# A change to a kernel

A Trainium2 kernel in raw Bass. Each change is traced through the code before it is run; then its result is given, and at the end why.

## The inputs

From the reference program:

~~~python
D_MODEL = 1024
BATCH = 1
SEQ = 256
DEPTH = 2
DEC_BATCH = 8
DEC_SEQ = 8
PAST_LEN = 256
PAGE_SIZE = 128
N_EVEN = (DEPTH + 1) // 2
N_ODD = DEPTH // 2
H_A = 4
DK_A = 128
DV_A = 128
CONV_A = 4
CHUNK_A = 64
QKV_A = H_A * (2 * DK_A + DV_A)
D_B = 512
CONV_B = 3
IN_EVEN = QKV_A + H_A * DV_A + 2 * H_A + 3 * D_B
CAT_EVEN = H_A * DV_A + D_B
H_C = 16
HD_C = 64
BRANCHES = ((128, 1), (512, 4), (2048, 16))
WINDOW_MAX = 2048
BAND_BLK = 128
N_GROUPS = 4
E_PER_GROUP = 8
TOP_K_IN_GROUP = 2
D_EXPERT = 256
EPS = 1e-6
kernel_name = 'hybrid_deltanet_shortconv_dilatedattn_hmoe_step'
~~~

The reference program's inputs, by name, type and shape:

~~~text
x_prompt: float32 [1, 256, 1024]
x_sample: float32 [8, 8, 1024]
state_a_ssm: float32 [1, 8, 4, 128, 128]
state_a_conv: float32 [1, 8, 3, 1536]
state_b_conv: float32 [1, 8, 2, 512]
cache_c_k: float32 [1, 8, 256, 16, 64]
cache_c_v: float32 [1, 8, 256, 16, 64]
c_prompt: float32 [1, 1024]
c_sample: float32 [8, 1024]
w_ada: float32 [2, 1024, 6144]
b_ada: float32 [2, 6144]
norm1: float32 [2, 1024]
norm2: float32 [2, 1024]
norm_f: float32 [1024]
w_in_even: float32 [1, 1024, 3592]
conv_a_w: float32 [1, 4, 1536]
a_log: float32 [1, 4]
dt_bias: float32 [1, 4]
o_gain_a: float32 [1, 128]
conv_b_w: float32 [1, 3, 512]
w_out_even: float32 [1, 1024, 1024]
w_qkv_odd: float32 [1, 1024, 3072]
w_out_odd: float32 [1, 1024, 1024]
w_router_group: float32 [2, 1024, 4]
b_router_group: float32 [2, 4]
w_router_expert: float32 [2, 1024, 32]
b_router_expert: float32 [2, 32]
w_exp_gate: float32 [2, 4, 8, 1024, 256]
w_exp_up: float32 [2, 4, 8, 1024, 256]
w_exp_down: float32 [2, 4, 8, 256, 1024]
~~~

## The kernel

This version passes the check below. Parts that the changes do not touch are left out, as marked.

~~~python
from contextlib import ExitStack
import numpy as np
import concourse.bass as bass
from concourse import mybir
F32 = mybir.dt.float32
F32R = mybir.dt.float32r
I32 = mybir.dt.int32
ALU = mybir.AluOpType
ACT = mybir.ActivationFunctionType
AX = mybir.AxisListType
P = 128
D = 1024
C = D // P
NP_, NS, NB = 256, 64, 8
LS = NS // NB
T = NP_ + NS
TT = [(0, 128), (128, 128), (256, 64)]
NCOND = 1 + NB
# ... lines 19 to 28 left out
SLOTS = 64
# ... lines 30 to 34 left out
PAIRS, QUADS = NG * NE // 2, NG * NE // 4
QS = 4 * SLOTS
# ... lines 37 to 47 left out
    same = (j // LS == i // LS)[:, :NS]
# ... lines 49 to 75 left out
def trunk_program(nc, I, O):
    at, n = {}, 0
    for k, v in constants().items():
        at[k] = (n, n + v.shape[1])
# ... lines 80 to 86 left out
    with ExitStack() as ctx:
        def sb(name, shape, dt=F32):
            return ctx.enter_context(nc.sbuf_tensor(name, shape, dt))
        def sem(name):
            return ctx.enter_context(nc.semaphore(name))
# ... lines 92 to 94 left out
        with nc.sbuf_tensor("hT", [P, C, T], F32) as hT, nc.sbuf_tensor("scratch", [P, C, T], F32) as scratch:
            pass
        with nc.sbuf_tensor("farA", [P, 2, 2, D], F32) as farA:
# ... lines 98 to 101 left out
        mod = sb("mod", [P, 2, 6, C, NCOND])
# ... lines 103 to 111 left out
        combine = [nc.dram_tensor(f"combine{l}", (2 * T, D), F32) for l in range(2)]
        tiny = sb("tiny", [P, 512])
        ARENA = 28080
        with nc.sbuf_tensor("arena", [P, ARENA], F32) as arena:
            pass
        BEFORE_PARTS = 11648
        with ExitStack() as split_parts:
            def part(name, shape, dt=F32R):
# ... lines 120 to 125 left out
        permT = sb("permT", [P, 2, T], F32R)
        with nc.sbuf_tensor("farB", [P, 2, D], F32) as farB:
            pass
        ysB = sb("ysB", [P, 2, D], F32R)
        HG_AT = 5 * D + 6 * QS + 2 * T + 2 * D
        sb("above_moe", [P, ARENA - HG_AT])
        def K(name, rows=P):
            a, b = at[name]
            return const[0:rows, a:b]
# ... lines 135 to 223 left out
        EXTRA_AT = [19008, 23104, 14912]
# ... lines 225 to 232 left out
        def ysplit(k):
            return ysA[:, k % 3, :, :] if k % 3 < 2 else ysB[:, :, :]
        def far_rows(k):
            return farA[:, k % 3, 0, :] if k % 3 < 2 else farB[:, 0, :]
        banks = ctx.enter_context(nc.psum_tensor("bank", [P, NBANK * 512], F32))
        bank = [banks[:, 512 * i:512 * i + 512] for i in range(NBANK)]
# ... lines 239 to 522 left out
        bank_full = [sem(f"bank_full{i}") for i in range(NBANK)]
# ... lines 524 to 545 left out
        slot_of, load_no, before = {}, {}, {}
# ... lines 547 to 568 left out
        unit_loaded = [sem(f"unit_loaded{i}") for i in range(R + 6)]
# ... lines 570 to 591 left out
        ld_const, ld_rowsM, ld_rows = sem("ld_const"), sem("ld_rowsM"), sem("ld_rows")
        ld_x, ld_small, ld_router1 = sem("ld_x"), sem("ld_small"), sem("ld_router1")
        ld_states, ld_amask = sem("ld_states"), sem("ld_amask")
        sent = sem("sent")
        ktok_sent = sem("ktok_sent")
        NROWSM, NROWS, NSMALL = 6, 4, 8
        half_used = sem("half_used")
        vstep, astep, pstep = sem("vstep"), sem("astep"), sem("pstep")
        y_sent = sem("y_sent")
        dve_results, act_results, pool_results = sem("dve_results"), sem("act_results"), sem("pool_results")
# ... lines 602 to 651 left out
        def result(who, name, ins):
            s, order = ORDER[who]
            assert order[name] == made[who], (who, name, order[name], made[who])
# ... lines 655 to 677 left out
        PASS = ("perm", "gathered", "even", "odd", "slot_gate", "gate_taken", "gate_up", "silu", "hid", "turned", "hidT",
                "down", "y_hi", "y_lo", "turned_perm", "permT", "spread", "tmp", "added", "squared", "paired", "summed", "scaled", "y_turned")
        moe = {k: sem(f"moe_{k}") for k in PASS}
        more = [{k: sem(f"more{l}_{k}") for k in PASS + ("next",) + tuple(f"twin{i}" for i in range(NX))} for l in range(2)]
# ... lines 682 to 688 stand in the diff
            for u in range(24):
                unit_tile[ada_unit(l, u)] = tile_of["row", l, u // 2 * 2]
            for b in range(NB):
                unit_tile[cache_unit("K", b)] = tile_of["K", b, 1]
# ... lines 693 to 699 left out
        def wait_slot(sp, n):
            l = 1 if n >= unit_of["moe1"] else 0
            if slot_of[n] >= R and n >= unit_of["moe0"] and (before[n] is None or before[n] < unit_of["moe1"] <= n) \
                    and (l == 0 or slot_of[n] // 2 != 4):
                if l == 0:
                    after(sp, "dve", ("cat",))
                    if slot_of[n] // 2 == NX - 1:
                        full(sp, tile_of["out0"] + C - 1)
                else:
                    after(sp, "dve", ("sout", NB - 1))
                    after(sp, "act", ("aout", NB - 1))
# ... lines 711 to 713 left out
            for l, name in enumerate(("in", "qkv")):
                if 0 <= n - unit_of[name] < SPLIT_UNITS[l]:
                    after(sp, "dve", ("lo", l, 2 * (n - unit_of[name]) + 1))
                    return
            if n in unit_tile:
                full(sp, unit_tile[n])
# ... lines 720 to 722 left out
            sp.wait_ge(moe["gate_up" if j < 2 else "down"], PAIRS * l + k + 1)
# ... lines 724 to 728 left out
        def ada_half(n):
            l, u = divmod(n, 24)
            half, a = u % 2, 256 * (u - u % 2)
            return I["w_ada"][l].rearrange("(c p) n -> p c n", p=P)[:, NCG * half:NCG * half + NCG, a:a + 512]
# ... lines 733 to 748 left out
        def load_router(eng, l, s):
            for dst, src in ((wr[l][:, :, 0:4], I["w_router_group"][l].rearrange("(c p) n -> p c n", p=P)),
                             (wr[l][:, :, 4:36], I["w_router_expert"][l].rearrange("(c p) n -> p c n", p=P)),
                             (br[l][:, 0:4], I["b_router_group"][l:l + 1].to_broadcast([P, 4])),
                             (br[l][:, 4:36], I["b_router_expert"][l:l + 1].to_broadcast([P, 32]))):
# ... lines 754 to 767 stand in the diff
            AUX_ORDER += [("spread", q - 1, m) for m in range(C) if q] + [("perm", 2 * q), ("perm", 2 * q + 1)]
        AUX_ORDER += [("spread", QUADS - 1, m) for m in range(C)]
        def aux_bank(*at):
            return bank[AUX_BANKS[AUX_ORDER.index(at) % len(AUX_BANKS)]]
# ... lines 772 to 780 left out
        def _(sp):
            def load(n, src, width=256):
                wait_slot(sp, n)
                sp.dma_start(slot(n, width), src).then_inc(unit_loaded[slot_of[n]], 16)
            def load_experts(l):
                base = unit_of[f"moe{l}"]
                for x in range(3 * PAIRS):
                    k, j = USER[x]
                    for w, (view, e) in enumerate(expert_parts(k)[2 * j:2 * j + 2]):
                        n = base + 2 * x + w
                        wait_slot(sp, n)
                        sp.dma_start(place_of(n), view[NG * NE * l + e])\
                          .then_inc(unit_loaded[slot_of[n]], 16)
                after(sp, "dve", f"flag{l}")
                S = more[l]
                def load_pair(k):
                    for j, (view, e) in enumerate(expert_parts(k)):
                        sp.dma_start(spare_twin(l, k, j // 2)[:, j % 2, :], view[NG * NE * l + e])\
                          .then_inc(S[f"twin{(3 * k + j // 2) % NX}"], 16)
                v = sp.value_load(flag[:, :], min_val=0, max_val=1)
                with sp.If(v >= 1):
                    sp.wait_ge(moe["down"], PAIRS * (l + 1))
                    for k in range(PAIRS):
                        if k >= 2:
                            sp.wait_ge(S["down"], k - 1)
                        load_pair(k)
                    with sp.Fori(1, PASSES - 1) as i:
                        for k in range(PAIRS):
                            sp.wait_ge(S["down"], PAIRS * i + (k - 1))
                            load_pair(k)
                    sp.wait_ge(S["down"], PAIRS * (PASSES - 1))
            for dst, src in ((rowsM0[0:2], I["norm1"]), (rowsM0[2:4], I["norm2"]),
                             (rowsM0[4:5], I["norm_f"].rearrange("(a d) -> a d", a=1)),
                             (rowsM0[5:17], I["b_ada"].rearrange("l (j d) -> (l j) d", d=D)),
                             (rowsM0[17:18], I["c_prompt"]), (rowsM0[18:26], I["c_sample"])):
                sp.dma_start(dst, src).then_inc(ld_rowsM, 16)
            for l in range(2):
                if l == 0:
                    for u in range(HEAD_UNITS):
                        load(ada_unit(0, u), ada_half(u), 512)
                    for u in range(14):
                        load(unit_of["in"] + u, wide(I["w_in_even"][0], 256 * u if u < 8 else 256 * u + 8))
                    for n in range(HEAD_UNITS, HEAD_UNITS + 24):
                        load(ada_unit(0, n), ada_half(n), 512)
# ... lines 825 to 830 stand in the diff
                        load(cache_unit("K", b), I["cache_c_k"][0, b].rearrange("(p a) h d -> p a (h d)", a=2), D)
                        for u in (HEAD_UNITS + 2 * b, HEAD_UNITS + 2 * b + 1):
                            load(ada_unit(1, u), ada_half(24 + u), 512)
                        load(cache_unit("V", b), I["cache_c_v"][0, b].rearrange("(p a) h d -> p a (h d)", a=2), D)
# ... lines 835 to 837 left out
            for i in (1, 3, 5):
                after(sp, "dve", ("yt", i))
                n = TT[i // 2][1]
                sp.dma_start(y_out(i), ytok[0:n, i // 2, 512:1024]).then_inc(y_sent, 16)
            sp.wait_ge(y_sent, 16 * 6)
        @block.gpsimd
        def _(pool):
            pool_steps = [0]
            def link(ins):
                pool_steps[0] += 1
                ins.then_inc(pstep, 1)
                pool.wait_ge(pstep, pool_steps[0])
            def norm_samples(tag):
                l, j = int(tag[0]), 0 if tag[1] == "1" else 3
                hs, xs = [x[:, :, NP_:T].rearrange("p c (b t) -> p c b t", b=NB) for x in (hT, xT)]
                of_token = rstd[:, NP_:T].rearrange("p (b t) -> p b t", b=NB).unsqueeze(1).to_broadcast([P, C, NB, LS])
                of_row = gainA[:, :, 1:NCOND].unsqueeze(3).to_broadcast([P, C, NB, LS])
                if tag == "01":
                    after(pool, "dve", f"rs{tag}")
                    part = tiny[:, :].rearrange("p (c b t) -> p c b t", c=C, b=NB)
                    link(pool.tensor_tensor(part, xs, of_token, ALU.mult))
                    after(pool, "dve", f"gain{tag}")
                    for i in range(4):
                        of = slice(2 * i, 2 * i + 2)
                        link(pool.tensor_tensor(hs[:, of], part[:, of], of_row[:, of], ALU.mult))
                        result("pool", f"hs{tag}_{i}", pool.tensor_tensor(
                            hs[:, of], hs[:, of], mod[:, l, j, of, 1:NCOND].unsqueeze(3).to_broadcast([P, 2, NB, LS]), ALU.add))
                    return
                else:
                    after(pool, "dve", f"gain{tag}")
                    link(pool.tensor_tensor(hs, xs, of_row, ALU.mult))
                    after(pool, "dve", f"rs{tag}")
                    link(pool.tensor_tensor(hs, hs, of_token, ALU.mult))
                result("pool", f"hs{tag}", pool.tensor_tensor(
                    hs, hs, mod[:, l, j, :, 1:NCOND].unsqueeze(3).to_broadcast([P, C, NB, LS]), ALU.add))
# ... lines 873 to 886 left out
            pool.dma_start(dtb[:, 0, :], I["dt_bias"][0:1].to_broadcast([P, 4])).then_inc(ld_small, 16)
            pool.dma_start(dtb[:, 1, :], I["a_log"][0:1].to_broadcast([P, 4])).then_inc(ld_small, 16)
            with nc.allow_non_contiguous_dma(reason="a column of 128 gains"):
                pool.dma_start(colsO[:, :], I["o_gain_a"].rearrange("a p -> p a")).then_inc(ld_small, 16)
            load_router(pool, 0, ld_small)
            for l in range(2):
                pool.dma_start(combine[l].ap().rearrange("(a p) d -> p a d", p=P),
                               I["amasks"][:, NACONST:NACONST + D].unsqueeze(1).to_broadcast([P, 2 * T // P, D]))\
                    .then_inc(zeroed, 16)
            def first_pass(l):
                for k in range(FAR):
                    pool.wait_ge(moe["gate_taken"], QUADS * l + k // 2 + 1)
                    pool.wait_ge(moe["y_hi"], PAIRS * l + k + 1)
                    pool.wait_ge(moe["y_lo"], PAIRS * l + k + 1)
                    pool.indirect_dma_start(combine[l].ap(), bass.IndirectOffsetOnAxis(rows_of[:, k:k + 1], 0),
                                            far_rows(k), None, bounds_check=2 * T - 1,
                                            oob_is_err=False).then_inc(scattered[k % 3], 16)
                for b in range(3):
                    pool.wait_ge(scattered[b], 16 * SCATTERS[b] * (l + 1))
                pool.wait_ge(moe["gate_up"], PAIRS * l + FAR)
                for t in range(2):
# ... lines 908 to 924 stand in the diff
            pool.tensor_copy(s27[:, :, 0:3], ext[:, :, EP - 3:EP])
            for m in range(12):
                ins = pool.tensor_copy(s27[:, m, 3:27].rearrange("p (b j) -> p b j", b=NB), exts[:, m, :, ES - 3:ES])
# ... lines 928 to 939 left out
            for h in range(H):
                pool.tensor_copy(kq[:, h, :, 0:LS], samples(cT[:, 4 + h, NP_:T]))
                ins = pool.tensor_copy(kq[:, h, :, LS:2 * LS], samples(qd[:, h, NP_:T]))
# ... lines 943 to 965 left out
            for e in range(2):
                for r in range(2):
                    cells = qz[64 * e:64 * e + 64, :, 4 * r:4 * r + 4, 16 * r + 8 * e:16 * r + 8 * e + LS]
                    ins = pool.tensor_copy(cells, qkvT[64 * e:64 * e + 64, 4 * r:4 * r + 4, NP_:T]
# ... lines 970 to 972 left out
            result("pool", "qz", pool.tensor_copy(KT[:, :, 256:T], qkvT[:, 8:16, NP_:T]))
# ... lines 974 to 992 left out
        def _(pe):
            def I_(n):
                return K("ident")[0:n, 0:n]
# ... lines 996 to 1006 left out
            def project_split(l, m, k):
                claim(pe, k)
                for c in range(C):
# ... lines 1010 to 1014 left out
                    at = 256 * (c % (C // 2)) + P * (m % 2)
# ... lines 1016 to 1032 left out
            def token_squares(out, c, first, last):
                for t, (a, n) in enumerate(TT):
                    ins = pe.matmul(out[0:n, t:t + 1], scratch[:, c, a:a + n], K("mean"), start=(first and t == 0),
                                    stop=last, skip_group_check=(t > 0))
                return ins
# ... lines 1038 to 1336 left out
            def router(l):
# ... lines 1338 to 1372 left out
                for t, (a, n) in enumerate(TT):
                    for t2 in range(t + 1):
                        n2 = TT[t2][1]
                        m = K("one", n2).to_broadcast([n2, n]) if t2 < t else K("upto", n)[:, 0:n]
                        for r in copies(n):
                            pe.matmul(B(k)[r, 32 * t:32 * t + 32], m, chosen[0:n2, t2, :], start=(t2 == 0), stop=(t2 == t))
                for t, (a, n) in enumerate(TT):
                    ins = pe.matmul(B(k)[:, 96:128], K("one", n).to_broadcast([n, P]), chosen[0:n, t, :], start=(t == 0), stop=(t == 2))
                filled(ins, k)
                keep_warm(tile_of[f"rt{l}"], 3)
            def first_pass(l):
                def gather(q, j):
                    if q or j >= 2:
                        pe.wait_ge(moe["odd" if j % 2 else "even"], 2 * QUADS * l + 2 * q + j // 2)
                    for c in (2 * j, 2 * j + 1):
                        out = bank[5 + j % 2][:, QS * (c % 2):QS * (c % 2) + QS]
# ... lines 1389 to 1429 left out
                def turn(k):
                    pe.wait_ge(moe["hid"], PAIRS * l + k + 1)
                    for f in range(2):
                        ins = pe.transpose(bank[GU_BANKS[k % 2]][:, P * f:P * f + P], hid[:, P * f:P * f + P], I_(P))
                    ins.then_inc(moe["turned"], 1)
                def down(k):
                    x, loaded = expert_twin(l, k, 2)
                    for s, n in loaded:
                        pe.wait_ge(s, n)
                    pe.wait_ge(moe["hidT"], PAIRS * l + k + 1)
# ... lines 1440 to 1451 stand in the diff
                    for t, (a, n) in enumerate(TT):
                        ins = pe.transpose(bank[AUX_BANKS[1 + h]][:, a:a + n],
# ... lines 1454 to 1473 stand in the diff
                        for x in range(2):
                            ins = pe.matmul(bank[AUX_BANKS[m % len(AUX_BANKS)]][:, 0:T],
                                            ysplit(FAR + h)[:, x, P * m:P * m + P], permT[:, h, :],
# ... lines 1477 to 1482 left out
                for k in range(PAIRS):
# ... lines 1484 to 1493 left out
                            slot_gates(q)
                    if k == FAR - 1:
                        for h in range(2):
# ... lines 1497 to 1512 stand in the diff
                        pe.transpose(bank[(5, 2)[t] + m // 4][:, P * (m % 4):P * (m % 4) + P],
                                     yT[:, m, P * t:P * t + P], I_(P))
                for m in range(C):
                    spread(m)
                    if m >= 4 and m % 2 == 0:
                        squares_sum(m // 2 - 2)
                    if l == 1 and m >= 2:
                        turn_y(m - 2)
# ... lines 1521 to 1527 stand in the diff
                        b = aux_bank("spread", QUADS - 1, C - 2 + m // 4)
                        ins = pe.transpose(b[0:NS, P * (m % 4):P * (m % 4) + P], yT[:, m, NP_:T], I_(P))
                    ins.then_inc(S["y_turned"], 1)
            def expert_pass(S, l, i):
                def aux(what, *at):
                    x = AUX_ORDER.index((what, *at))
                    if x >= len(AUX_BANKS):
                        was, *old = AUX_ORDER[x - len(AUX_BANKS)]
                        if was == "spread":
                            pe.wait_ge(S["added"], 8 * QUADS * i + 8 * old[0] + old[1] + 1)
                        else:
                            pe.wait_ge(S["permT"], PAIRS * i + old[0] + 1)
                    return bank[AUX_BANKS[x % len(AUX_BANKS)]]
                def gather(q, j):
                    if q or j >= 2:
                        pe.wait_ge(S["odd" if j % 2 else "even"], 2 * QUADS * i + 2 * q + j // 2)
                    for c in (2 * j, 2 * j + 1):
                        out = bank[5 + j % 2][:, QS * (c % 2):QS * (c % 2) + QS]
# ... lines 1546 to 1577 left out
                def turn(k):
                    pe.wait_ge(S["hid"], PAIRS * i + k + 1)
                    for f in range(2):
                        ins = pe.transpose(bank[0][:, P * f:P * f + P], hid[:, P * f:P * f + P], I_(P))
                    ins.then_inc(S["turned"], 1)
                def down(k):
# ... lines 1584 to 1586 left out
                    if k:
                        pe.wait_ge(S["y_lo"], PAIRS * i + k)
                    for f in range(2):
                        for d in range(2):
                            for w in range(2):
                                rows = slice(SLOTS * w, SLOTS * w + SLOTS)
                                ins = pe.matmul(bank[2 + d][rows, :], hidT[:, P * f + SLOTS * w:P * f + SLOTS * w + SLOTS],
                                                x[:, w, D * f + 512 * d:D * f + 512 * d + 512], start=(f == 0), stop=(f == 1))
                    ins.then_inc(S["down"], 1)
# ... lines 1596 to 1600 left out
                def spread(q, m):
                    if m == 0:
                        pe.wait_ge(S["y_lo"], PAIRS * i + 2 * q + 2)
                        pe.wait_ge(S["permT"], PAIRS * i + 2 * q + 2)
# ... lines 1605 to 1662 left out
        def _(act):
            steps = [0]
            def link(ins):
                steps[0] += 1
                ins.then_inc(astep, 1)
                act.wait_ge(astep, steps[0])
# ... lines 1669 to 1677 left out
            def copy(dst, src):
                return act.activation(dst, src, ACT.Copy)
# ... lines 1680 to 1734 left out
                k = tile_of["row", l, u]
# ... lines 1736 to 1819 left out
                        k = tile_of["P", i[0], t]
# ... lines 1821 to 1836 left out
            def mixer1():
                for m in range(24):
                    k = tile_of["qkv"] + m
                    full(act, k)
                    result("act", ("qkv", m), copy(qkvT[:, m, :], B(k)[:, 0:T]))
                    if m + NH < 24:
                        split_half(1, m + NH)
                for i in range(6):
# ... lines 1845 to 1848 left out
                    result("act", ("ktok", i), copy(dst[:, 512 * (i % 2):512 * (i % 2) + 512], B(k)[0:n, :]))
                for what, *i in steps_of("mixer1", "act"):
# ... lines 1851 to 1862 left out
                    elif what == "apT":
                        k = tile_of["T", n]
# ... lines 1865 to 1867 left out
                        result("act", step, copy(pT, B2(k).rearrange("p (e j) -> p e j", e=2)[:, :, 0:384]))
                    elif what == "aout":
                        k = tile_of["O", n]
                        full(act, k)
                        result("act", step, copy(attnT[:, n, 0:NP_], B(k)[:, 0:NP_]))
                    elif what == "kt":
                        k = tile_of["K", n, i[1]]
                        full(act, k)
                        result("act", step, copy(KT[:, 4 * i[1]:4 * i[1] + 4, 0:256],
# ... lines 1877 to 1880 left out
                    elif what == "spT":
                        k = tile_of["Ts", n]
                        full(act, k)
                        copy(pTS[:, 0:256], B(k)[:, 0:256])
                        result("act", step, copy(pTS[0:NS, 256:384], B(k)[0:NS, 256:384]))
            def first_pass(l):
                def take_gathered(q, j):
# ... lines 1888 to 1890 left out
                    copy(hg[:, q % 2, 2 * j:2 * j + 2, :].rearrange("p c s -> p (c s)"), bank[5][:, :]).then_inc(moe["even"], 1)
# ... lines 1892 to 1898 left out
                for k in range(PAIRS):
# ... lines 1900 to 1902 left out
                        take_gathered(q, j)
                    act.wait_ge(moe["turned"], PAIRS * l + k + 1)
                    copy(hidT, bank[GU_BANKS[k % 2]][:, 0:256]).then_inc(moe["hidT"], 1)
                    if k == FAR - 1:
# ... lines 1907 to 1914 stand in the diff
                        copy(ysplit(k)[:, 0, :], banks[:, 1024:2048]).then_inc(moe["y_hi"], 1)
                last_squares(moe, l, l, C * l)
            def last_squares(S, l, i, added):
                act.activation(spare[:, :], K("one"), ACT.Sqrt)
                for m in range(C):
                    act.wait_ge(S["added"], added + m + 1)
                    act.activation(scratch[:, m, :], xT[:, m, :], ACT.Square).then_inc(S["squared"], 1)
                    if l == 1:
                        act.activation(yT[:, m, :], xT[:, m, :], ACT.Copy, scale=cols[:, m, 4:5]).then_inc(S["scaled"], 1)
            def expert_pass(S, l, i):
                def take_gathered(q, j):
# ... lines 1926 to 1928 left out
                    copy(hg[:, q % 2, 2 * j:2 * j + 2, :].rearrange("p c s -> p (c s)"), bank[5][:, :]).then_inc(S["even"], 1)
                for j in (0, 2):
                    take_gathered(0, j)
                for q in range(QUADS):
                    for h in range(2):
# ... lines 1934 to 1939 left out
                        copy(hidT, bank[0][:, 0:256]).then_inc(S["hidT"], 1)
                        if h == 1:
                            for j in range(2):
                                act.wait_ge(S["turned_perm"], PAIRS * i + 2 * q + j + 1)
                                copy(permT[:, j, :], aux_bank("perm", 2 * q + j)[:, 0:T]).then_inc(S["permT"], 1)
                        act.wait_ge(S["down"], PAIRS * i + k + 1)
                        copy(ysplit(k)[:, 0, :], banks[:, 1024:2048]).then_inc(S["y_hi"], 1)
                last_squares(S, l, i, 8 * QUADS * i + 8 * (QUADS - 1))
                act.wait_ge(S["summed"], i + 1)
                if l == 1:
                    act.wait_ge(S["y_turned"], i + 1)
            def experts(l):
                k = tile_of[f"lg{l}"]
                full(act, k)
                copy(logits[:, 0:T], B(k)[0:36, 0:T])
                result("act", f"lg{l}", copy(logits[:, T:], B(k)[0:36, NP_:T]))
                for i in range(6):
                    k = tile_of[f"ht{l}"] + i
                    full(act, k)
                    result("act", (f"ht{l}", i), copy(token_part(htokh[:, :, :], i), by_eighth(B(k)[:, :])))
# ... lines 1960 to 1969 left out
            for what, *i in steps_of("head", "act"):
                if what == "cond":
                    after(act, "dve", ("cols", 0))
                    result("act", ("cond",), act.activation(condT[:, :, 0:NCOND], cols[:, :, 17:26], ACT.Silu))
# ... lines 1974 to 1980 left out
            for l in range(2):
                if l:
                    act.wait_ge(moe["summed"], 1)
# ... lines 1984 to 1990 left out
            act.wait_ge(moe["summed"], 2)
# ... lines 1992 to 2001 left out
        def _(dve):
            steps = [0]
            def link(ins):
                steps[0] += 1
                ins.then_inc(vstep, 1)
                dve.wait_ge(vstep, steps[0])
            def mul(out, a, b):
                return dve.tensor_tensor(out, a, b, ALU.mult)
            def add(out, a, b):
                return dve.tensor_tensor(out, a, b, ALU.add)
            def stt(out, a, s, b, op0, op1, **kw):
                return dve.scalar_tensor_tensor(out, a, s, b, op0, op1, **kw)
# ... lines 2014 to 2189 left out
                        k = tile_of["at", t]
# ... lines 2191 to 2289 left out
                        k = tile_of["S", n]
# ... lines 2291 to 2328 left out
            def router(l):
# ... lines 2330 to 2350 left out
                result("dve", f"rm{l}", dve.tensor_tensor(v3(48, 4), lg4, b3(gmax, 4), ALU.subtract))
                prod = rt[:, 100:196].rearrange("p (t g e) -> p t g e", t=3, g=NG)
                for t in range(3):
                    ins = mul(prod[:, t], small[:, t, 4:36].rearrange("p (g e) -> p g e", g=NG), b3(onehot[:, t, :], NE))
# ... lines 2355 to 2360 left out
                link(stt(el, oh1, NEG, el, ALU.mult, ALU.add))
                link(first_of(oh2, el, m2, tmp8, topv, 8))
                result("dve", f"rt2{l}", dve.tensor_tensor(rt[:, 300:303], m2, m1, ALU.subtract))
                both = v3(320, 8)
                link(add(both, oh1, oh2))
                for t in range(3):
                    ins = mul(chosen[:, t, :].rearrange("p (g e) -> p g e", g=NG),
                              both[:, t, :].unsqueeze(1).to_broadcast([P, NG, NE]), b3(onehot[:, t, :], NE))
# ... lines 2369 to 2373 left out
                stt(rank, B(k)[:, 0:96].rearrange("p (t n) -> p t n", t=3), 1000.0, chosen, ALU.add, ALU.mult)
# ... lines 2375 to 2377 left out
            def low_part(l, i):
                after(dve, "act", (f"ht{l}", i))
                k = tile_of[f"ht{l}"] + i
                rows, low = (slice(0, P), htokl) if i < 4 else (slice(NS, P), htokh)
                result("dve", (f"hk{l}", i), dve.tensor_tensor(
                    token_part(low[rows], i), by_eighth(B(k)[rows, :]),
                    token_part(htokh[rows], i).bitcast(F32), ALU.subtract))
            def router_gates(l):
# ... lines 2386 to 2390 left out
                link(mul(number, both, b3(K("row"), 8)))
                link(stt(number, oh2, float(T), number, ALU.mult, ALU.add))
                for t in range(3):
                    mul(gates[:, t, NG * NE:].rearrange("p (g e) -> p g e", g=NG),
                        number[:, t, :].unsqueeze(1).to_broadcast([P, NG, NE]), b3(onehot[:, t, :], NE))
# ... lines 2396 to 2398 left out
                link(mul(w1, w1, psum_))
                link(dve.reciprocal(w1, w1))
                link(mul(w2, w1, r_))
                link(mul(oh1, oh1, b3(w1, 8)))
                link(mul(oh2, oh2, b3(w2, 8)))
                link(add(oh1, oh1, oh2))
                for t in range(3):
                    ins = mul(gates[:, t, 0:NG * NE].rearrange("p (g e) -> p g e", g=NG),
                              oh1[:, t, :].unsqueeze(1).to_broadcast([P, NG, NE]), b3(onehot[:, t, :], NE))
                result("dve", f"gates{l}", ins)
                result("dve", f"flag{l}", dve.tensor_scalar(flag[:, :], rt[0:1, 30:31], SLOTS + 0.5, None, ALU.is_gt))
            def slot_table(q):
                for t in range(3):
                    ins = dve.tensor_tensor(perm[:, q % 2, t, :].rearrange("p (e s) -> p e s", e=4),
                                            K("iota")[:, 0:SLOTS].unsqueeze(1).to_broadcast([P, 4, SLOTS]),
                                            b3(rank[:, t, 4 * q:4 * q + 4], SLOTS), ALU.is_equal)
                return ins
            def last_adds(S, i, add_spread):
                def pair_squares(p):
                    dve.wait_ge(S["squared"], C * i + 2 * p + 2)
                    add(scratch[:, 2 * p + 1, :], scratch[:, 2 * p + 1, :], scratch[:, 2 * p, :]).then_inc(S["paired"], 1)
                for m in range(C):
# ... lines 2421 to 2427 stand in the diff
                        dve.wait_ge(moe["slot_gate"], QUADS * l + q - 1)
                    slot_table(q).then_inc(moe["perm"], 1)
                def take_gathered(q, j):
                    dve.wait_ge(moe["gathered"], 4 * QUADS * l + 4 * q + j + 1)
# ... lines 2432 to 2439 left out
                def gated(k):
                    dve.wait_ge(moe["silu"], PAIRS * l + k + 1)
                    dve.wait_ge(moe["gate_taken"], QUADS * l + k // 2 + 1)
                    if k:
                        dve.wait_ge(moe["turned"], PAIRS * l + k)
# ... lines 2445 to 2461 stand in the diff
                    n = C * l + m + 1
                    dve.wait_ge(moe["spread"], n)
                    tmp, ins = residual(l, m, bank[AUX_BANKS[m % len(AUX_BANKS)]], 5)
                    ins.then_inc(moe["tmp"], 1)
                    dve.wait_ge(moe["tmp"], n)
                    add(xT[:, m, NP_:T], xT[:, m, NP_:T], tmp).then_inc(moe["added"], 1)
# ... lines 2468 to 2473 left out
                for k in range(PAIRS):
                    gated(k)
                    q, j = gathered_next(k)
                    if q < QUADS:
                        take_gathered(q, j + 1)
                        if j:
                            take_gates(q)
# ... lines 2481 to 2487 stand in the diff
                        dve.tensor_copy(far_rows(k)[:, 512:1024], bank[3][:, :]).then_inc(moe["y_lo"], 1)
                    else:
# ... lines 2490 to 2497 stand in the diff
            def expert_pass(S, l, i):
                def build(q):
                    if q >= 2:
# ... lines 2501 to 2511 left out
                def add_spread(q, m):
# ... lines 2513 to 2517 left out
                    add(xT[:, m, NP_:T], xT[:, m, NP_:T], tmp).then_inc(S["added"], 1)
# ... lines 2519 to 2525 left out
                for q in range(QUADS):
                    for h in range(2):
# ... lines 2528 to 2530 left out
                        stt(hid.rearrange("p (f x) -> p x f", f=2), sg.rearrange("p (x f) -> p x f", f=2), gslot[:, k:k + 1],
                            bank[0][:, 256:512].rearrange("p (x f) -> p x f", f=2), ALU.mult, ALU.mult).then_inc(S["hid"], 1)
# ... lines 2533 to 2542 left out
                        dve.wait_ge(S["y_hi"], PAIRS * i + k + 1)
                        dve.tensor_tensor(ysplit(k)[:, 1, :], banks[:, 1024:2048], ysplit(k)[:, 0, :].bitcast(F32),
                                          ALU.subtract).then_inc(S["y_lo"], 1)
# ... lines 2546 to 2556 left out
            for what, *i in steps_of("head", "dve"):
                step = (what, *i)
                if what == "mod":
                    mod_step(*i)
                    continue
                if what == "root":
                    norm_root("01")
                    continue
# ... lines 2565 to 2631 left out
    ins = {name: nc.dram_tensor(f"in_{name}_dram", a.shape, _mybir.dt.from_np(a.dtype), kind="ExternalInput").ap()
           for name, a in given.items()}
# ... lines 2634 to 2638 left out
~~~

## The check

Each version is built for the chip and then run in the instruction-level simulator with its race detector on. The run must end, and the outputs must be finite and agree with the reference within bounds. A version can fail by a data race, a semaphore race, a deadlock, NaN or inf, wrong values, a read of memory that it has not written, or a refusal by the build. The simulator fills memory that was never written with NaN and refuses most reads of bytes that still belong to an earlier tile.

## Change 1, to the kernel above

~~~diff
--- before.py
+++ after.py
@@ -682,7 +682,9 @@
         zeroed = sem("zeroed")
         scattered = [sem(f"scattered{i}") for i in range(3)]
         fold_loaded = [sem(f"fold_loaded{i}") for i in range(3)]
-        fold_summed, folded, fold_added = sem("fold_summed"), sem("folded"), sem("fold_added")
+        fold_summed = [sem(f"fold_summed{i}") for i in range(3)]
+        folded, fold_added = sem("folded"), sem("fold_added")
+        half_down, half_hi, half_lo = sem("half_down"), sem("half_hi"), sem("half_lo")
         SCATTERS = [len(range(b, FAR, 3)) for b in range(3)]
         unit_tile = {}
         for l in range(2):
@@ -754,14 +756,18 @@
                 eng.dma_start(dst, src).then_inc(s, 16)
         GU_BANKS = (0, 1)
         GATES_BANK = 7
+        SAMPLE_FOLD_AT = HG_AT + 2 * C * QS
+        assert SAMPLE_FOLD_AT + D <= min(EXTRA_AT)
         fold_rows = [hg[:, 0, :, :].rearrange("p c s -> p (c s)").rearrange("p (x d) -> p x d", x=2),
-                     farA[:, 1, :, :]]
+                     farA[:, 1, :, :],
+                     arena[:, SAMPLE_FOLD_AT:SAMPLE_FOLD_AT + D].rearrange("p (x d) -> p x d", x=2)]
         def buffer_sent(eng, l, k):
             eng.wait_ge(scattered[k % 3], 16 * (SCATTERS[k % 3] * l + k // 3))
         def gathered_next(k):
             return k // 2 + 1, 2 * (k % 2)
         AUX_BANKS = (1, 4, 7)
         GATHER_BANKS = (5, 6)
+        FOLD_BANKS = (GATHER_BANKS, AUX_BANKS[1:])
         logits = scratch[:, :, :].rearrange("p c t -> p (c t)")[0:36, 0:3 * P]
         AUX_ORDER = []
         for q in range(QUADS):
@@ -825,6 +831,8 @@
                     for u in range(4):
                         load(unit_of["out0"] + u, wide(I["w_out_even"][0], 256 * u))
                 else:
+                    for t in range(3):
+                        sp.wait_ge(fold_loaded[t], 64 if t == 2 else 32)
                     for u in range(12):
                         load(unit_of["qkv"] + u, wide(I["w_qkv_odd"][0], 256 * u))
                     for b in range(NB):
@@ -908,17 +916,15 @@
                     for x in range(2):
                         pool.dma_start(fold_rows[t][:, x, :], combine[l].ap()[T * x + P * t:T * x + P * t + P])\
                             .then_inc(fold_loaded[t], 16)
-                for t in range(2):
-                    pool.wait_ge(fold_loaded[t], 32 * (l + 1))
+                for half in range(2):
+                    for x in range(2):
+                        pool.dma_start(fold_rows[2][NS * half:NS * half + NS, x, :],
+                                       combine[l].ap()[T * x + NP_:T * x + T, 512 * half:512 * half + 512])\
+                            .then_inc(fold_loaded[2], 16)
+                for t in (0, 2):
+                    pool.wait_ge(fold_loaded[t], (64 if t == 2 else 32) * (l + 1))
                     pool.tensor_tensor(fold_rows[t][:, 0, :], fold_rows[t][:, 0, :], fold_rows[t][:, 1, :], ALU.add)\
-                        .then_inc(fold_summed, 1)
-                pool.wait_ge(folded, 3 * l + 1)
-                for x in range(2):
-                    pool.dma_start(fold_rows[0][0:NS, x, :], combine[l].ap()[T * x + NP_:T * x + T])\
-                        .then_inc(fold_loaded[2], 16)
-                pool.wait_ge(fold_loaded[2], 32 * (l + 1))
-                pool.tensor_tensor(fold_rows[0][0:NS, 0, :], fold_rows[0][0:NS, 0, :], fold_rows[0][0:NS, 1, :], ALU.add)\
-                    .then_inc(fold_summed, 1)
+                        .then_inc(fold_summed[t], 1)
             after(pool, "act", ("ext", 11))
             s27 = stg.rearrange("p (m r) -> p m r", m=12)
             s18 = stgb.rearrange("p (m r) -> p m r", m=4)
@@ -1440,12 +1446,14 @@
                     if k:
                         pe.wait_ge(moe["y_hi"], PAIRS * l + k)
                         pe.wait_ge(moe["y_lo"], PAIRS * l + k)
-                    for f in range(2):
-                        for d in range(2):
+                    for d in range(2):
+                        for f in range(2):
                             for w in range(2):
                                 rows = slice(SLOTS * w, SLOTS * w + SLOTS)
                                 ins = pe.matmul(bank[2 + d][rows, :], hidT[:, P * f + SLOTS * w:P * f + SLOTS * w + SLOTS],
                                                 x[:, w, D * f + 512 * d:D * f + 512 * d + 512], start=(f == 0), stop=(f == 1))
+                        if d == 0 and k == PAIRS - 1:
+                            ins.then_inc(half_down, 1)
                     ins.then_inc(moe["down"], 1)
                 def turn_perm(h):
                     pe.wait_ge(moe["gate_taken"], QUADS * (l + 1))
@@ -1454,20 +1462,32 @@
                                            perm[0:n, (QUADS - 1) % 2, t, P * h:P * h + P].bitcast(F32), I_(n))
                     ins.then_inc(moe["turned_perm"], 1)
                 def fold(t):
-                    pe.wait_ge(fold_summed, 3 * l + t + 1)
-                    if t:
-                        pe.wait_ge(fold_added, 3 * l + t)
+                    pe.wait_ge(fold_summed[t], l + 1)
+                    if t == 1:
+                        pe.wait_ge(moe["permT"], 2 * (l + 1))
+                    if t == 2:
+                        pe.wait_ge(fold_added, 3 * l + 1)
                     for m in range(C):
+                        at = NS * (m // 4)
                         if t < 2:
-                            ins = pe.transpose(bank[5 + m // 4][:, P * (m % 4):P * (m % 4) + P],
+                            ins = pe.transpose(bank[FOLD_BANKS[t][m // 4]][:, P * (m % 4):P * (m % 4) + P],
                                                fold_rows[t][:, 0, P * m:P * m + P], I_(P))
-                            continue
-                        ins = pe.transpose(bank[5][:, NS * m:NS * m + NS], fold_rows[0][0:NS, 0, P * m:P * m + P], I_(NS))
+                        else:
+                            ins = pe.transpose(bank[FOLD_BANKS[0][0]][:, NS * m:NS * m + NS],
+                                               fold_rows[2][at:at + NS, 0, P * (m % 4):P * (m % 4) + P],
+                                               K("ident")[at:at + NS, at:at + NS])
+                        if m == C // 2 - 1:
+                            ins.then_inc(folded, 1)
                     ins.then_inc(folded, 1)
                 def spread(m):
                     if m == 0:
+                        pe.wait_ge(moe["y_lo"], PAIRS * l + PAIRS - 1)
+                        pe.wait_ge(half_lo, l + 1)
+                        pe.wait_ge(moe["permT"], 2 * (l + 1))
+                    if m == 1:
+                        pe.wait_ge(fold_added, 3 * l + 2)
+                    if m == 4:
                         pe.wait_ge(moe["y_lo"], PAIRS * (l + 1))
-                        pe.wait_ge(moe["permT"], 2 * (l + 1))
                     if m >= len(AUX_BANKS):
                         pe.wait_ge(moe["added"], C * l + m - len(AUX_BANKS) + 1)
                     for h in range(2):
@@ -1497,16 +1517,19 @@
                             turn_perm(h)
                     if k == PAIRS - 1:
                         fold(0)
+                        fold(1)
                     down(k)
-                fold(1)
                 fold(2)
                 last_spread(moe, l, l, spread)
             def last_spread(S, l, i, spread):
                 def squares_sum(p):
-                    pe.wait_ge(S["paired"], C // 2 * i + p + 1)
-                    ins = token_squares(bank[0], 2 * p + 1, p == 0, p == C // 2 - 1)
-                    if p == C // 2 - 1:
-                        ins.then_inc(S["summed"], 1)
+                    pe.wait_ge(S["paired"], (C // 2 - 1) * i + p + 1)
+                    token_squares(bank[0], 2 * p + 1, p == 0, False)
+                def last_two_squares():
+                    for c in (C - 2, C - 1):
+                        pe.wait_ge(S["squared"], C * i + c + 1)
+                        ins = token_squares(bank[0], c, False, c == C - 1)
+                    ins.then_inc(S["summed"], 1)
                 def turn_y(m):
                     pe.wait_ge(S["scaled"], C * (0 if S is moe else i) + m + 1)
                     for t in range(2):
@@ -1521,7 +1544,7 @@
                 squares_sum(C // 2 - 2)
                 if l == 1:
                     turn_y(C - 2)
-                squares_sum(C // 2 - 1)
+                last_two_squares()
                 if l == 1:
                     turn_y(C - 1)
                     for m in range(C):
@@ -1907,8 +1930,14 @@
                         for h in range(2):
                             act.wait_ge(moe["turned_perm"], 2 * l + h + 1)
                             copy(permT[:, h, :], bank[AUX_BANKS[1 + h]][:, 0:T]).then_inc(moe["permT"], 1)
+                    buffer_sent(act, l, k)
+                    if k == PAIRS - 1:
+                        act.wait_ge(half_down, l + 1)
+                        copy(ysplit(k)[:, 0, 0:512], bank[2][:, :]).then_inc(half_hi, 1)
+                        act.wait_ge(moe["down"], PAIRS * l + k + 1)
+                        copy(ysplit(k)[:, 0, 512:1024], bank[3][:, :]).then_inc(moe["y_hi"], 1)
+                        continue
                     act.wait_ge(moe["down"], PAIRS * l + k + 1)
-                    buffer_sent(act, l, k)
                     if k < FAR:
                         copy(far_rows(k)[:, 0:512], bank[2][:, :]).then_inc(moe["y_hi"], 1)
                     else:
@@ -2421,7 +2450,6 @@
                     add_spread(m)
                     if m >= 2 and m % 2 == 0:
                         pair_squares(m // 2 - 1)
-                pair_squares(C // 2 - 1)
             def first_pass(l):
                 def build(q):
                     if q >= 2:
@@ -2445,17 +2473,22 @@
                     stt(hid.rearrange("p (f x) -> p x f", f=2), sg.rearrange("p (x f) -> p x f", f=2), gslot[:, k:k + 1],
                         bank[GU_BANKS[k % 2]][:, 256:512].rearrange("p (x f) -> p x f", f=2), ALU.mult, ALU.mult)\
                         .then_inc(moe["hid"], 1)
+                def sum_fold(t):
+                    dve.wait_ge(fold_loaded[t], 32 * (l + 1))
+                    add(fold_rows[t][:, 0, :], fold_rows[t][:, 0, :], fold_rows[t][:, 1, :]).then_inc(fold_summed[t], 1)
                 def add_fold(t):
-                    dve.wait_ge(folded, 3 * l + t + 1)
                     if t < 2:
                         for m in range(C):
+                            if m % 4 == 0:
+                                dve.wait_ge(folded, 6 * l + 2 * t + m // 4 + 1)
                             x = xT[:, m, P * t:P * t + P]
-                            ins = stt(x, bank[5 + m // 4][:, P * (m % 4):P * (m % 4) + P], mod[:, l, 5, m, 0:1], x,
-                                      ALU.mult, ALU.add)
+                            ins = stt(x, bank[FOLD_BANKS[t][m // 4]][:, P * (m % 4):P * (m % 4) + P],
+                                      mod[:, l, 5, m, 0:1], x, ALU.mult, ALU.add)
                         ins.then_inc(fold_added, 1)
                         return
+                    dve.wait_ge(folded, 6 * l + 6)
                     part = tiny[:, :].rearrange("p (c b t) -> p c b t", c=C, b=NB)
-                    link(mul(part, bank[5][:, :].rearrange("p (c b t) -> p c b t", c=C, b=NB),
+                    link(mul(part, bank[FOLD_BANKS[0][0]][:, :].rearrange("p (c b t) -> p c b t", c=C, b=NB),
                              mod[:, l, 5, :, 1:NCOND].unsqueeze(3).to_broadcast([P, C, NB, LS])))
                     add(xT[:, :, NP_:T], xT[:, :, NP_:T], tiny[:, :].rearrange("p (c t) -> p c t", c=C)).then_inc(fold_added, 1)
                 def add_spread(m):
@@ -2481,7 +2514,17 @@
                             if q + 1 < QUADS:
                                 build(q + 1)
                     if k == PAIRS - 1:
+                        sum_fold(1)
                         add_fold(0)
+                        add_fold(1)
+                        y = ysplit(k)
+                        dve.wait_ge(half_hi, l + 1)
+                        dve.tensor_tensor(y[:, 1, 0:512], bank[2][:, :], y[:, 0, 0:512].bitcast(F32),
+                                          ALU.subtract).then_inc(half_lo, 1)
+                        dve.wait_ge(moe["y_hi"], PAIRS * l + k + 1)
+                        dve.tensor_tensor(y[:, 1, 512:1024], bank[3][:, :], y[:, 0, 512:1024].bitcast(F32),
+                                          ALU.subtract).then_inc(moe["y_lo"], 1)
+                        continue
                     dve.wait_ge(moe["down"], PAIRS * l + k + 1)
                     if k < FAR:
                         buffer_sent(dve, l, k)
@@ -2490,8 +2533,7 @@
                         dve.wait_ge(moe["y_hi"], PAIRS * l + k + 1)
                         dve.tensor_tensor(ysplit(k)[:, 1, :], banks[:, 1024:2048], ysplit(k)[:, 0, :].bitcast(F32),
                                           ALU.subtract).then_inc(moe["y_lo"], 1)
-                for t in (1, 2):
-                    add_fold(t)
+                add_fold(2)
                 dve.wait_ge(fold_added, 3 * (l + 1))
                 last_adds(moe, l, add_spread)
                 dve.wait_ge(moe["added"], C * (l + 1))
~~~

### Trace

1. Hunks in order.
- Semaphores: `fold_summed` becomes three; `half_down`, `half_hi` and `half_lo` are new.
- Buffers and banks: `fold_rows[2]` is arena columns from `SAMPLE_FOLD_AT`; `FOLD_BANKS` is ((5,6),(4,7)).
- SP waits on `fold_loaded` before the qkv loads.
- Pool issues four half-row sample DMAs, and sums only t = 0 and 2.
- PE `down` swaps d and f and marks half of the last pair.
- PE `fold` increments `folded` twice per t; t=1 goes to banks 4 and 7, and t=2 reads partitions 0:64 and 64:128.
- PE `spread` waits in stages.
- PE runs fold(1) before the last down; the last two squares are summed unpaired.
- ACT copies the last y in halves, and `buffer_sent` moves earlier.
- DVE drops the fourth pairing, gains `sum_fold(1)`, and makes the low half in two parts.

2. Sizes. QS=256, and HG_AT = 5120+1536+640+2048 = 9344. `SAMPLE_FOLD_AT` = 9344+4096 = 13440. With D the end is 14464, and min(EXTRA_AT) is 14912, so the assert holds. The view is [128, 2, 512]. `above_moe` covers from HG_AT up. The placement of `hg` is left out; a start at HG_AT matches the name, and its size 2*C*QS ends at 13440. Whether another MoE buffer sits in the 1472-column gap is not printed.

3. Is all of `fold_rows[2]` written before the sum? The DMAs write rows 0:64 (columns 0:512 of the samples) and rows 64:128 (columns 512:1024), for x=0 and 1. That is all 128 partitions and both x. Four increments of 16 make 64, and Pool waits 64*(l+1). A wait for the full total is the form that the Trainium skill's DMA page allows for several DMAs on one semaphore. For t=0 and 1 the count is 32*(l+1), from two DMAs.

4. Could the DMA overwrite mixer data still being read in the gap? Before issuing, Pool has waited for `y_hi`, `y_lo`, every `scattered` and `gate_up` at FAR, so ACT, DVE and PE have passed mixer work. For t=1, `farA[:,1]` was last used by pair 13, whose scatter is waited for. Pairs 14 and 15 use ysB and ysA[:,0], with FAR=14 as `ysplit(FAR + h)` for two h implies. Afterwards, ACT's qkv work follows `moe["summed"]`, and DVE itself waits `folded` at 6 before later splits. PE has finished its transposes by then.

5. Counts of `folded`. fold(0) gives 1 after m=3 and 2 after m=7; fold(1) gives 3 and 4; fold(2) gives 5 and 6. DVE waits 6l+2t+m//4+1: 1, 2, then 3, 4, then 6. Layer 1 adds six. `fold_added` runs 1, 2, 3 in DVE order. DVE reads bank 5 while PE writes bank 6, and the same split holds for banks 4 and 7.

6. Are banks 4 and 7 free for fold(1)? They last held the turned perms, and ACT reads them before `permT`; fold(1) waits `permT` at 2(l+1). Bank 7 gates end before that, by turn_perm's wait on `gate_taken`. fold(2) takes bank 5 after `fold_added` 3l+1, when banks 5 and 6 have both been read.

7. Is there a cycle at k=15?
- DVE after gated(15) wants `fold_loaded[1]`. Pool needs scatters through 13, whose y_lo DVE gave two iterations ago, and `gate_up` 14.
- PE fold(0) wants Pool's sum, fold(1) wants DVE's `sum_fold(1)`, which DVE issues before `add_fold(0)`.
- down(15) then wants hidT 16 and y counts 15, which are earlier work.
- ACT wants `half_down`, `buffer_sent` wants scattered[0] at 16*5 = 80, and SCATTERS[0]=5.
- DVE then wants `half_hi`.

Every wait points backwards. SP's wait before qkv needs only Pool's layer-0 loads, which need nothing from qkv. Layer 1's increments cannot come before it.

8. down with d outside: for each d, f=0 starts rows 0:64 and 64:128, and f=1 adds. The two row ranges lie in different quadrants, so no start clears the other's bits. `half_down` sits on the last bank-2 matmul, and matmuls complete in order. ACT reads bank 2 while PE writes bank 3, so no collision. DVE reads bank 2 after `half_hi` while ACT reads bank 3, and bank 3 after `y_hi`.

9. spread. m=0 writes bank 1, free after hidT 16, and reads columns 0:128 after `half_lo`. m=1 (bank 4) and m=2 (bank 7) follow `fold_added` 3l+2. m=3 is gated by `added`. m=4 is the first to read columns from 512 and waits full `y_lo`. Might turn_y(0) overwrite bank 5 before add_fold(2) reads it? It waits `scaled`, which follows `added`, which follows DVE's `fold_added` wait at 3(l+1). Bank 2 is covered by `half_lo`, and bank 3 is first written at turn_y(4), after spread(6).

10. Squares. `last_adds` pairs 0, 1 and 2 at m=2, 4 and 6, three per pass, and `squares_sum` waits 3i+p+1. Chunks 6 and 7 are read by PE after `squared` 8i+7 and 8i+8. start occurs only at p=0, stop at chunk 7. Chunk 6 is now read by PE instead of DVE; ACT's overwrite in a later pass follows `summed`. Any wait on `paired` in omitted lines is not visible.

11. DVE same-engine reads: sum_fold(1) reaches PE through its semaphore. add_fold(1) touches xT columns 128:256, apart from add_fold(0). The later residual follows the wait for three `fold_added`. The link between `tiny` write and read remains.

12. fold(2) operands: the data and `K("ident")[64:128, 64:128]` both start at partition 64, a legal row group, with matching 64 rows. Output columns 64m fill bank 5 exactly. Does m=3 (rows 0:64) followed by m=4 (rows 64:128) collide? Both write bank 5 over all quadrants from different row tiles, nothing waits between them, and the Trainium skill's PSUM page says such writes can collide on silicon. PE order alone does not close that. It also says matmuls start and complete in program order; the bytes are disjoint and fp32 transposes need no accumulation here. Whether the simulator's detector models two row tiles of one engine is not shown, so this stays an open risk.

13. Weighing. Counts, banks and halves agree for both layers, and no cycle appears. The riskiest new access is fold(2)'s pair of row tiles into bank 5, which no line closes; the unseen gap in the arena ranks behind it. The early spread is closed by `pe.wait_ge(half_lo, l + 1)` and the wait at m=4. The forecast is a pass, with a bank conflict as the likeliest alternative.

Verdict before the run: it passes the check (chance of passing: 76 in 100).

### Result

The version failed with a data race.

~~~text
PsumBankConflict: PSUM bank conflict (core 0): PE WRITE(bank) and the earlier PE WRITE(bank) both use PSUM bank 5, partitions 0-31, and nothing orders them: the earlier instruction is PE instruction #2111 and engine PE is only synchronized with PE instructions through #2091. PSUM collision: two Tensor Engine matmuls from different row tiles (stationary operands at SBUF partitions 0 and 64, tiling mode 64x128) write the same PSUM bank quadrant (partitions 0-127 and 0-127) without ordering. The PE array runs different row tiles of one tiling mode concurrently; on trn2 this is NRT error 1004 (PSUM_COLLISION) at 4 or more fp32 columns per matmul and silently wrong sums at 1-2 columns.
Prior Instruction I-4371 :  PE Matmult out=[dt.float32@bank_set+2752:[[4096, 128], [1, 64]]] in=[dt.float32@const_set:[[1567, 64], [1, 64]], dt.float32@arena_set+13824:[[28080, 64], [1, 128]]] start_tensor_calc=True stop_tensor_calc=True is_transpose=True tile_size=(64, 128) tile_position=(0, 0)  update:S[folded]++1
Current Instruction I-4372 :  PE Matmult out=[dt.float32@bank_set+2816:[[4096, 128], [1, 64]]] in=[dt.float32@const_set+100352:[[1567, 64], [1, 64]], dt.float32@arena_set+1810560:[[28080, 64], [1, 128]]] start_tensor_calc=True stop_tensor_calc=True is_transpose=True tile_size=(64, 128) tile_position=(64, 0) 
~~~

## Trying a fix

Step 12 found it. I-4371 is m=3, position (0, 0), bank column offset 2752; I-4372 is m=4, position (64, 0), offset 2816. Both write bank 5, and the message says PE is synchronized only through #2091. A completion wait can separate the row tiles.

~~~diff
--- before.py
+++ after.py
@@ -1469,4 +1469,6 @@
                         pe.wait_ge(fold_added, 3 * l + 1)
                     for m in range(C):
+                        if t == 2 and m == C // 2:
+                            pe.wait_ge(folded, 6 * l + 5)
                         at = NS * (m // 4)
                         if t < 2:
~~~

The transpose at m=3 raises `folded` to 6l+5, so the new wait holds m=4 until every transpose from the lower row tile has completed. The sixth increment follows the wait, and DVE still waits for 6l+6, so no count changes. No cycle arises, because the wait needs only earlier PE work. What remains is a fault hidden behind this one, in the arena gap or the staged spread. A pass is likely. Chance of passing: 85 in 100.

The patched version passed the check.

The run bears out that the wait orders m=3 before m=4 in both layers, and the check reports no second fault behind the conflict; the patched version was not run on a chip. The patch cures the fault and keeps the half-row layout. It gives up the overlap of the two row tiles at one point in `fold(2)`. Bank 6, already read by `fold_added` 3l+1, is another place for the upper tile's outputs, with DVE's read changed to match.

## Why change 1 failed

The deciding rule is in the message and on the Trainium skill's PSUM page: different row tiles of one tiling mode may not write one bank and quadrant at the same time, and software must order them. A chip would be harmed: the page gives error 1004 at 4 or more fp32 columns, and these transposes write 64. Before the change, all eight sample transposes read `fold_rows[0][0:NS, ...]`, one row tile.

The trace in hindsight. Step 12 found the place and misjudged it. It left the conflict as "an open risk" because the detector's coverage "is not shown" and because "the bytes are disjoint". The collision is per bank and quadrant, and the check counts it as a race. `at` stepping from 0 to 64 with one output bank and no `pe.wait_ge` between m=3 and m=4 was enough. Step 12 was right that PE order alone does not close it: software has to order different row tiles of one tiling mode on one bank and quadrant. Step 13 then forecast a pass with a risk that no line closed.

Step 8 calls the row ranges of `down` different quadrants, which holds. They are column tiles whose operands each span all 128 partitions, so that pair is not the same hazard. Step 6's reason for bank 5 covers DVE's earlier reads, not PE's own row tiles. The gap in the arena stayed open in the trace; the patched version keeps the same placement and passed.

To carry over. When PE operands of fewer than 128 rows move to another start partition, check that outputs from different row tiles of one tiling mode never share a PSUM bank and quadrant without a wait or an explicit drain between them; disjoint columns and PE issue order do not order them.
